# A change to a kernel

A Trainium2 kernel in raw Bass. Each change is traced through the code before it is run; then its result is given, and at the end why.

## The inputs

From the reference program:

~~~python
D_MODEL = 1024
BATCH = 1
SEQ = 512
DEPTH = 2
HEAD_DIM = 64
GRID_W = 64
ROPE_THETA = 10000.0
EPS = 1e-6
BLOCK = 128
NEG = -1e30
WIN_HEADS = 4
WIN_KV = 2
WIN_RADIUS = 128
AX_HEADS = 4
AX_KV = 2
DIL_HEADS = 4
DIL_KV = 2
DIL_PATTERNS = ((128, 1), (512, 4), (2048, 16))
MLA_HEADS = 4
MLA_Q_RANK = 256
MLA_KV_RANK = 128
MLA_NOPE = 64
MLA_ROPE = 32
MLA_V = 64
N_GROUPS = 4
GROUP_W = 4 * HEAD_DIM
MIX_WIDTH = N_GROUPS * GROUP_W
IN_SIZES = (WIN_HEADS * HEAD_DIM, WIN_KV * HEAD_DIM, WIN_KV * HEAD_DIM,
            AX_HEADS * HEAD_DIM, AX_KV * HEAD_DIM, AX_KV * HEAD_DIM,
            DIL_HEADS * HEAD_DIM, DIL_KV * HEAD_DIM, DIL_KV * HEAD_DIM,
            MLA_Q_RANK, MLA_KV_RANK, MLA_ROPE)
IN_COLS = sum(IN_SIZES)
PEER_KEYS = 128
PEER_N = PEER_KEYS * PEER_KEYS
PEER_HEADS = 8
PEER_DK = 256
PEER_TOPK = 16
PEER_CHUNK = 128
kernel_name = "hybrid_parallel_heads_peer_encoder"
_drawn_inputs = setup_inputs
def setup_inputs(seed: int = 0) -> dict:
    key = jax.random.key(seed)
    ks = jax.random.split(key, 18)
    f32 = jnp.float32
    def nrm(k, shape, scale):
        return jax.random.normal(k, shape, f32) * scale
    def gain(k, shape):
        return 1.0 + 0.05 * jax.random.normal(k, shape, f32)
    return {
        'x': nrm(ks[0], (BATCH, SEQ, D_MODEL), 1.0),
        'g_mix': gain(ks[1], (DEPTH, D_MODEL)),
        'w_in': nrm(ks[2], (DEPTH, D_MODEL, IN_COLS), D_MODEL ** -0.5),
        'win_sink': nrm(ks[3], (DEPTH, WIN_HEADS), 0.5),
        'ax_q_norm': gain(ks[4], (DEPTH, HEAD_DIM)),
        'ax_k_norm': gain(ks[5], (DEPTH, HEAD_DIM)),
        'mla_q_norm': gain(ks[6], (DEPTH, MLA_Q_RANK)),
        'mla_kv_norm': gain(ks[7], (DEPTH, MLA_KV_RANK)),
        'mla_w_uq': nrm(ks[8], (DEPTH, MLA_Q_RANK, MLA_HEADS * (MLA_NOPE + MLA_ROPE)), MLA_Q_RANK ** -0.5),
        'mla_w_ukv': nrm(ks[9], (DEPTH, MLA_KV_RANK, MLA_HEADS * (MLA_NOPE + MLA_V)), MLA_KV_RANK ** -0.5),
        'g_group': gain(ks[10], (DEPTH, N_GROUPS, GROUP_W)),
        'w_out': nrm(ks[11], (DEPTH, MIX_WIDTH, D_MODEL), MIX_WIDTH ** -0.5),
        'g_ffn': gain(ks[12], (DEPTH, D_MODEL)),
        'peer_w_q': nrm(ks[13], (DEPTH, D_MODEL, PEER_HEADS * PEER_DK), D_MODEL ** -0.5),
        'peer_sub_keys': nrm(ks[14], (DEPTH, PEER_HEADS, 2, PEER_KEYS, PEER_DK // 2), (PEER_DK // 2) ** -0.5),
        'peer_u': nrm(ks[15], (DEPTH, PEER_N, D_MODEL), D_MODEL ** -0.5),
        'peer_v': nrm(ks[16], (DEPTH, PEER_N, D_MODEL), PEER_HEADS ** -0.5),
        'g_final': gain(ks[17], (D_MODEL,)),
    }
def setup_inputs(seed=0):
    import zlib
    import numpy as np
    out = dict(_drawn_inputs(seed))
    spreads = {}
    factors = {'win_sink': 8.0}
    for name, (base, spread) in spreads.items():
        noise = np.random.default_rng([zlib.crc32(name.encode()), seed]).standard_normal(out[name].shape)
        drawn = base * np.exp(spread * noise) if base else spread * noise
        out[name] = __import__('jax').numpy.asarray(drawn.astype(out[name].dtype))
    for name, factor in factors.items():
        out[name] = (out[name] * factor).astype(out[name].dtype)
    return out
~~~

## The kernel

This version passes the check below. Parts that the changes do not touch are left out, as marked.

~~~python
from contextlib import ExitStack
import concourse.bass as bass
from concourse import mybir
ALU = mybir.AluOpType
ACT = mybir.ActivationFunctionType
AX = mybir.AxisListType
F32 = mybir.dt.float32
U32 = mybir.dt.uint32
I32 = mybir.dt.int32
P = 128
SEQ, D = 512, 1024
DEPTH = 2
NT = SEQ // P
KD = D // P
EPS = 1e-6
HD = 64
NH = 4
GROUP_W = NH * HD
ZW = 3 * 512 + 256 + 128 + 32
GRP = 512
Z_CQ, Z_CKV, Z_KR = 1536, 1792, 1920
QKH = 6
MQ = 96
ZCH, ZC = 4, ZW // 4
# ... lines 25 to 30 left out
R = 8
# ... lines 32 to 38 left out
NQ0 = 4
QB = HC // NQ0
ROUTES = NT + 2
HEADS = [(g, h) for g in (0, 2, 1, 3) for h in range(NH)]
UNITS = len(HEADS) * NT
MASKED = 2 * NH * NT
AHEAD = 3
BANKS = 3
# ... lines 47 to 53 stand in the diff
def psum_jobs():
    jobs = []
    def two(kind, n, start=0):
        for i in range(n):
            jobs.append(((kind, i), "ACT" if (i + start) % 2 == 0 else "DVE"))
    two("hT", KD)
    two("z", ZCH * NT)
    def qk(i):
        g, h = HEADS[i]
        jobs.append((("qT", i), "ACT"))
        if g == 3 or h % 2 == 0:
            jobs.append((("kT", i), "DVE"))
    qk(0)
    for u in range(UNITS):
        if u % NT == 0 and u // NT + 1 < len(HEADS):
            qk(u // NT + 1)
        if u == MLA_AT:
            two("cT", 3, 1)
        elif u == MLA_AT + 1:
# ... lines 73 to 80 stand in the diff
                jobs.append((("q0", i), "ACT"))
        else:
            kind, t = step
            for i in (2 * t, 2 * t + 1):
                jobs.append(((kind, i), "ACT" if kind == "hT2" else "DVE"))
    for i in range(HC):
        jobs.append((("qry", i), "ACT"))
    return jobs
# ... lines 89 to 93 left out
COUNT = {"ACT": 0, "DVE": 0}
# ... lines 95 to 97 left out
def trunk(nc, x, w_in, w_out, w_q, w_uq, w_ukv, subk, peer_u, peer_v, g_mix, g_ffn, g_group, g_final, g_c, g_qk,
          sink, rope, rope_m, masks, out):
    with ExitStack() as ctx:
        def sb(name, shape, dt=F32):
            return ctx.enter_context(nc.sbuf_tensor(name, shape, dt))
        def sem(name):
            return ctx.enter_context(nc.semaphore(name))
        X = sb("X", [P, NT, D])
        H = sb("H", [P, NT, D])
        HT = sb("HT", [P, KD, SEQ])
        WB = sb("WB", [P, WQ_SLOTS * D])
        QRY = sb("QRY", [P, HC, SEQ])
        SH = sb("SH", [P, NT * ZW + 3 * NT * SEQ])
        GA = sb("GA", [P, D])
        GG = sb("GG", [P, D])
        GC = sb("GC", [P, 384])
        GQK = sb("GQK", [P, 2, HD])
        SK = sb("SK", [P, NH])
        ROPE = sb("ROPE", [P, 4, NT, HD])
        ROPM = sb("ROPM", [P, 2, NT, 32])
        ID = sb("ID", [P, P])
# ... lines 119 to 122 left out
        SS = sb("SS", [P, 32])
        RST = sb("RST", [P, 32])
        NSK = sb("NSK", [P, NH])
# ... lines 126 to 128 left out
        SE = sb("SE", [P, 2, NT])
        QT = sb("QT", [P, 2, SEQ])
        KT = sb("KT", [P, 2, SEQ])
        BK = ctx.enter_context(nc.psum_tensor("BK", [P, 8, 512], F32))
        hflat = H[:].rearrange("p t d -> p (t d)")
        QU_AT, KC_AT = 0, NT * NH * MQ
        QU = hflat[:, 0:NT * NH * MQ].rearrange("p (t n) -> p t n", t=NT)
        KC = hflat[:, NT * NH * MQ:2 * NT * NH * MQ].rearrange("p (t h n) -> p t h n", t=NT, h=NH)
# ... lines 137 to 154 stand in the diff
            return SH[:, place[0] - n:place[0]]
        SUBK = shared(2048).rearrange("p (a n) -> p a n", a=HC)
        QST = shared(2048).rearrange("p (a n) -> p a n", a=HC)
        HCUR = shared(D)
        ACC = shared(D)
        DIAG = shared(NDIAG * P).rearrange("p (n m) -> p n m", n=NDIAG)
        S12 = shared(HC * TOPK).rearrange("p (a k) -> p a k", a=HC)
        I12 = shared(HC * TOPK).bitcast(U32).rearrange("p (a k) -> p a k", a=HC)
# ... lines 163 to 180 left out
        assert place[0] <= NT * ZW + 3 * NT * SEQ
        WZ_AT = [R * D, 0, KD * ZC, R * D]
        WZ = [WB[:, a:a + KD * ZC].rearrange("p (k n) -> p k n", k=KD) for a in WZ_AT]
        WO = qflat[:, 0:KD * D].rearrange("p (k n) -> p k n", k=KD)
        WQ = [WB[:, i * D:(i + 1) * D].rearrange("p (k n) -> p k n", k=KD) for i in range(WQ_SLOTS)]
        RING = [WB[:, i * D:(i + 1) * D] for i in range(R)]
        OUT = BK[:, 7, :].rearrange("p (t n) -> p t n", t=NT)
        SC = BK[:, 0:4, :].rearrange("p b (a n) -> p (b a) n", n=PK)
        YV = BK[:, 4:6, :].rearrange("p b n -> p (b n)")
# ... lines 190 to 196 left out
        psum_full = sem("psum_full")
        act_free, dve_free = sem("act_free"), sem("dve_free")
        act_sq, dve_var, act_rt = sem("act_sq"), sem("dve_var"), sem("act_rt")
        h_ready, c_ready = sem("h_ready"), sem("c_ready")
        qkd_ready, b_ready, ac_ready = sem("qkd_ready"), sem("b_ready"), sem("ac_ready")
        s_full, s_max, p_ready, y_ready = sem("s_full"), sem("s_max"), sem("p_ready"), sem("y_ready")
        o_full, o_free = sem("o_full"), sem("o_free")
# ... lines 204 to 212 left out
        def bank(name):
            return 4 + INDEX[name] % BANKS
        def freed(eng, l, name):
            s = act_free if ENG[name] == "ACT" else dve_free
            eng.wait_ge(s, l * COUNT[ENG[name]] + ORD[name] + 1)
        def full(eng, l, name):
            eng.wait_ge(psum_full, l * NJ + INDEX[name] + 1)
        block = ctx.enter_context(nc.Block())
        @block.sync
        def _(sp):
            sp.dma_start(X[:], x[0].rearrange("(t p) d -> p t d", p=P)).then_inc(ld_x, 16)
# ... lines 224 to 228 left out
            sp.dma_start(WB[:, WZ_AT[0]:WZ_AT[0] + KD * ZC], w_in[0, 0]).then_inc(ld_wz[0], 16)
            with sp.Fori(0, DEPTH) as l:
                sp.wait_ge(layer_open, l + 1)
                for c in (1, 2):
                    sp.dma_start(WB[:, WZ_AT[c]:WZ_AT[c] + KD * ZC], w_in[l, c]).then_inc(ld_wz[c], 16)
                sp.dma_start(GG[:], g_group[bass.ds(l, 1)].broadcast_to([P, D])).then_inc(ld_attn, 16)
# ... lines 235 to 237 left out
                sp.dma_start(SK[:], sink[bass.ds(l, 1)].broadcast_to([P, NH])).then_inc(ld_attn, 16)
# ... lines 239 to 242 left out
                full(sp, l, ("z", NT - 1))
                sp.dma_start(WB[:, WZ_AT[3]:WZ_AT[3] + KD * ZC], w_in[l, 3]).then_inc(ld_wz[3], 16)
                full(sp, l, ("z", ZCH * NT - 1))
                for i in range(WQ_SLOTS):
                    s = (i + R) % WQ_SLOTS
                    sp.dma_start(WB[:, s * D:(s + 1) * D], w_q[l, i]).then_inc(ld_wq[i], 16)
                sp.wait_ge(h_ready, l * 2 * NT + NT)
# ... lines 250 to 256 stand in the diff
                    s = (i + R) % WQ_SLOTS
                    sp.dma_start(WB[:, s * D:(s + 1) * D], w_q[l, i]).then_inc(ld_wq[i], 16)
                nxt = sp.snap((l + 1) % DEPTH)
                sp.wait_ge(h_ready, (l + 1) * 2 * NT)
                sp.dma_start(GA[:], g_mix[bass.ds(nxt, 1)].broadcast_to([P, D])).then_inc(ld_ga, 16)
                for i in range(HC - QB):
                    full(sp, l, ("qry", i))
                    s = R + i % QB
                    sp.dma_start(WB[:, s * D:(s + 1) * D], w_q[l, i]).then_inc(ld_wq[i], 16)
                full(sp, l, ("qry", HC - 1))
                sp.dma_start(WB[:, WZ_AT[0]:WZ_AT[0] + KD * ZC], w_in[nxt, 0]).then_inc(ld_wz[0], 16)
            sp.wait_ge(layer_open, DEPTH + 1)
            sp.wait_ge(ld_ga, DEPTH * 32 + 16)
            sp.wait_ge(ld_wz[0], (DEPTH + 1) * 16)
            sp.dma_start(GA[:], g_final.broadcast_to([P, D])).then_inc(ld_gf, 16)
            for t in range(NT):
                sp.wait_ge(h_ready, DEPTH * 2 * NT + t + 1)
# ... lines 274 to 276 left out
        def _(pool):
            dve_need, pe_need = pool.alloc_register("dve_need"), pool.alloc_register("pe_need")
            u_need, v_need = pool.alloc_register("u_need"), pool.alloc_register("v_need")
            nc.gpsimd.memset(ID[:], 0.0)
            pool.drain()
            nc.gpsimd.affine_select(out=ID[:], in_=ID[:], compare_op=ALU.not_equal, fill=1.0, base=0,
# ... lines 283 to 289 left out
            with pool.Fori(0, DEPTH) as l:
                for g in (0, 2):
                    last = NT if g == 0 else ZCH * NT
                    freed(pool, l, ("z", last - 2))
                    freed(pool, l, ("z", last - 1))
                    zz = Z[:, :, g * GRP:g * GRP + QKH * HD].rearrange("p t (h n) -> p t h n", n=HD)
# ... lines 296 to 298 left out
                    nc.gpsimd.tensor_tensor(sc[:, :, :, 0:32], zz[:, :, :, 32:64], sin[:, :, :, 0:32], ALU.mult)
                    nc.gpsimd.tensor_tensor(sc[:, :, :, 32:64], zz[:, :, :, 0:32], sin[:, :, :, 32:64], ALU.mult)
                    pool.drain()
                    nc.gpsimd.tensor_tensor(zz, zz, cos, ALU.mult)
                    pool.drain()
                    nc.gpsimd.tensor_tensor(zz, zz, sc, ALU.add).then_inc(ac_ready, 1)
                    pool.drain()
# ... lines 306 to 334 left out
        def _(pe):
            pe.wait_ge(ident_done, 1)
            pe.wait_ge(ld_const, 16 * 6)
            with pe.Fori(0, DEPTH) as l:
                def begin(name):
                    i = INDEX[name]
                    if i >= BANKS:
                        freed(pe, l, JOBS[i - BANKS][0])
                    return BK[:, bank(name), :]
                def transpose_tokens(kind, src, ready):
                    for k in range(KD):
                        b = begin((kind, k))
                        for t in range(NT):
                            if k == 0:
                                ready(t)
                            ins = nc.tensor.transpose(b[:, t * P:(t + 1) * P], src(t, k), ID[:])
                        ins.then_inc(psum_full, 1)
                def transposed(kind):
                    freed(pe, l, (kind, KD - 2))
                    freed(pe, l, (kind, KD - 1))
# ... lines 355 to 357 left out
                for c in range(ZCH):
                    pe.wait_ge(ld_wz[c], (l + 1) * 16)
                    for t in range(NT):
# ... lines 361 to 365 left out
                        ins.then_inc(psum_full, 1)
                pe.wait_ge(ld_attn, (l + 1) * 16 * 8)
                def latents_turned():
                    pe.wait_ge(c_ready, l + 1)
                    pe.wait_ge(ac_ready, (l + 1) * 2)
                    for k in range(3):
# ... lines 372 to 375 left out
                        ins.then_inc(psum_full, 1)
                def latent_queries():
                    freed(pe, l, ("cT", 0))
                    freed(pe, l, ("cT", 1))
                    for t in range(NT):
# ... lines 381 to 384 left out
                        ins.then_inc(psum_full, 1)
                def latent_keys():
                    freed(pe, l, ("cT", 2))
                    for t in range(NT):
                        b = begin(("kv", t))
                        nc.tensor.matmul(b, CT[:, 2, t * P:(t + 1) * P], WUKV, start=True, stop=True)\
                            .then_inc(psum_full, 1)
                def queries(i):
                    g, h = HEADS[i]
# ... lines 394 to 400 left out
                    b = begin(("qT", i))
                    for t in range(NT):
                        q = QU_AT + (t * NH + h) * MQ
                        src = hflat[:, q:q + P] if g == 3 else Z[:, t, g * GRP + h * HD:g * GRP + h * HD + P]
                        ins = nc.tensor.transpose(b[:, t * P:(t + 1) * P], src, ID[:])
                    ins.then_inc(psum_full, 1)
                    if ("kT", i) in INDEX:
                        b = begin(("kT", i))
                        for t in range(NT):
                            c = g * GRP + GROUP_W + h // 2 * HD
                            k = KC_AT + (t * NH + h) * MQ
                            src = hflat[:, k:k + P] if g == 3 else Z[:, t, c:c + P]
                            ins = nc.tensor.transpose(b[:, t * P:(t + 1) * P], src, ID[:])
                        ins.then_inc(psum_full, 1)
                def scores(u):
                    i, t = u // NT, u % NT
                    g, h = HEADS[i]
                    w = MQ if g == 3 else P
                    keys = KTM[:, h % 2, :] if g == 3 else KT[:, (h // 2) % 2, :]
                    if t == 0:
                        freed(pe, l, ("qT", i))
                        if ("kT", i) in INDEX:
                            freed(pe, l, ("kT", i))
                    if u >= NT:
                        if HEADS[(u - NT) // NT][0] in (0, 2):
# ... lines 426 to 429 left out
                    nc.tensor.matmul(BK[:, t, ks], QT[0:w, i % 2, t * P:(t + 1) * P], keys[:, ks],
                                     start=True, stop=True).then_inc(s_full, 1)
                def turn(u):
                    pe.wait_ge(p_ready, l * UNITS + u + 1)
                    b = begin(("pT", u))
                    for kt in key_tiles(u):
                        ins = nc.tensor.transpose(b[:, kt * P:(kt + 1) * P], PR[:, u % NT, kt * P:(kt + 1) * P], ID[:])
                    ins.then_inc(psum_full, 1)
                def product(u):
                    i, t = u // NT, u % NT
                    g, h = HEADS[i]
                    freed(pe, l, ("pT", u))
                    if t == 0:
                        pe.wait_ge(o_free, l * len(HEADS) + i + 1)
                    for kt in key_tiles(u):
                        c = g * GRP + GROUP_W + 2 * HD
                        v = VD[:, kt, h // 2 * P:h // 2 * P + P] if g == 3 else Z[:, kt, c:c + P]
# ... lines 447 to 452 stand in the diff
                for u in range(UNITS):
                    if u % NT == 0 and u // NT + 1 < len(HEADS):
                        queries(u // NT + 1)
                    if u + AHEAD < UNITS:
# ... lines 457 to 469 stand in the diff
                        b = begin(("out", 2 * t + n))
                        for k in range(KD):
                            ins = nc.tensor.matmul(b, HT[:, k, t * P:(t + 1) * P], WO[:, k, n * 512:(n + 1) * 512],
                                                   start=(k == 0), stop=(k == KD - 1))
                        ins.then_inc(psum_full, 1)
                def norm_turned(t):
                    for n in range(2):
                        b = begin(("hT2", 2 * t + n))
                        if n == 0:
                            pe.wait_ge(h_ready, l * 2 * NT + NT + t + 1)
                        for m in range(KD // 2):
                            k = n * KD // 2 + m
                            ins = nc.tensor.transpose(b[:, m * P:(m + 1) * P], H[:, t, k * P:(k + 1) * P], ID[:])
                        ins.then_inc(psum_full, 1)
# ... lines 484 to 487 left out
                def first_queries():
                    freed(pe, l, ("hT2", 0))
                    freed(pe, l, ("hT2", 1))
                    for i in range(NQ0):
                        b = begin(("q0", i))
                        for m in range(QB):
                            a = i * QB + m
                            pe.wait_ge(ld_wq[a], l * (32 if a < HC - QB else 16) + 16)
                            for k in range(KD):
                                ins = nc.tensor.matmul(b[:, m * P:(m + 1) * P], WQ[(a + R) % WQ_SLOTS][:, k, :],
                                                       HT[:, k, 0:P], start=(k == 0), stop=(k == KD - 1))
                        ins.then_inc(psum_full, 1)
                        if i == 2:
                            pe.wait_ge(ld_sub, (l + 1) * 16)
                            freed(pe, l, ("q0", 1))
                            key_scores(range(HC // 2))
                    freed(pe, l, ("q0", 3))
                    key_scores(range(HC // 2, HC))
                for step in OUT_STEPS:
                    if step[0] == "out":
                        project(step[1])
                    elif step[0] == "hT2":
                        norm_turned(step[1])
                    else:
                        first_queries()
                freed(pe, l, ("hT2", 2 * NT - 2))
                freed(pe, l, ("hT2", 2 * NT - 1))
                for i in range(HC):
                    a = (i + HC - QB) % HC
                    b = begin(("qry", i))
                    if i >= QB:
                        pe.wait_ge(ld_wq[a], (l + 1) * 32)
                    for k in range(KD):
                        ins = nc.tensor.matmul(b[:, 0:SEQ - P], WQ[R + i % QB][:, k, :], HT[:, k, P:SEQ],
                                               start=(k == 0), stop=(k == KD - 1))
                    ins.then_inc(psum_full, 1)
# ... lines 524 to 545 left out
        def _(act):
            def copy_out(l, name, dst, src):
                full(act, l, name)
                nc.scalar.copy(dst, src).then_inc(act_free, 1)
            def square_sums(l, n):
                for t in range(NT):
                    nc.scalar.activation(H[:, t, :], X[:, t, :], ACT.Square, accum_out=SS[:, t:t + 1]).then_inc(act_sq, 1)
            def root(l, n, cols, at=0):
                act.wait_ge(dve_var, l * ROOTS + n + 1)
                nc.scalar.activation(RST[:, at:at + cols], SS[:, at:at + cols], ACT.Sqrt).then_inc(act_rt, 1)
            act.wait_ge(ld_x, 16)
            act.wait_ge(ident_done, 1)
            with act.Fori(0, DEPTH) as l:
                act.wait_ge(layer_open, l + 1)
                square_sums(l, 0)
                root(l, 0, NT)
                for k in range(0, KD, 2):
                    copy_out(l, ("hT", k), HT[:, k, :], BK[:, bank(("hT", k)), :])
                for i in range(0, ZCH * NT, 2):
                    c, t = i // NT, i % NT
                    copy_out(l, ("z", i), Z[:, t, c * ZC:(c + 1) * ZC], BK[:, bank(("z", i)), 0:ZC])
                    if i == 2 * NT + 2:
                        root(l, 1, LATENTS)
                def latents(u):
                    if u == MLA_AT:
                        copy_out(l, ("cT", 1), CT[:, 1, :], BK[:, bank(("cT", 1)), :])
                    if u == MLA_AT + 1:
                        for t in range(0, NT, 2):
                            copy_out(l, ("qu", t), QU[:, t, :], BK[:, bank(("qu", t)), 0:NH * MQ])
                    if u == MLA_AT + 2:
                        for t in range(0, NT, 2):
                            kv = BK[:, bank(("kv", t)), :].rearrange("p (h n) -> p h n", h=NH)
                            full(act, l, ("kv", t))
                            nc.scalar.copy(KC[:, t, :, 0:HD], kv[:, :, 0:HD])
                            nc.scalar.copy(VD[:, t, :].rearrange("p (h n) -> p h n", h=NH), kv[:, :, HD:2 * HD])\
                                .then_inc(act_free, 1)
                def queries(i):
                    w = MQ if HEADS[i][0] == 3 else P
                    scale = {0: 1.0, 1: HD ** -0.5, 2: 1.0, 3: MQ ** -0.5}[HEADS[i][0]]
                    full(act, l, ("qT", i))
                    nc.scalar.activation(QT[0:w, i % 2, :], BK[0:w, bank(("qT", i)), :], ACT.Copy, scale=scale)\
                        .then_inc(act_free, 1)
                def probs(u):
                    i, t = u // NT, u % NT
                    g, h = HEADS[i]
                    act.wait_ge(s_max, l * UNITS + u + 1)
                    if u >= NT:
                        full(act, l, ("pT", u - NT))
                    bias = NM[:, i % 2, t:t + 1]
                    rows = RS[:, i % 2, t:t + 1]
                    if g in (0, 2):
                        ks = slice(key_tiles(u)[0] * P, (key_tiles(u)[-1] + 1) * P)
                        ins = nc.scalar.activation(PR[:, t, ks], PR[:, t, ks], ACT.Exp, bias=bias, scale=-1.0,
                                                   accum_out=rows)
                    else:
                        ins = nc.scalar.activation(PR[:, t, :], BK[:, t, :], ACT.Exp, bias=bias, accum_out=rows)
# ... lines 602 to 607 stand in the diff
                    probs(u)
                for u in range(UNITS):
                    if u % NT == 0 and u // NT + 1 < len(HEADS):
                        queries(u // NT + 1)
                    if u + AHEAD - 1 < UNITS:
                        probs(u + AHEAD - 1)
# ... lines 614 to 635 stand in the diff
                                 BK[:, bank(("hT2", 2 * t + n)), :].rearrange("p (k n) -> p k n", n=P))
                second_norm(0)
                norm_out(0)
                for i in range(NQ0):
                    copy_out(l, ("q0", i), QST[:, i * QB:(i + 1) * QB, :].rearrange("p a n -> p (a n)"),
                             BK[:, bank(("q0", i)), :])
                def queries_out(n):
                    for i in n:
                        copy_out(l, ("qry", i), QRY[:, (i + HC - QB) % HC, P:SEQ],
                                 BK[:, bank(("qry", i)), 0:SEQ - P])
# ... lines 646 to 657 left out
                act.drain()
                with act.Fori(0, NT) as t:
# ... lines 660 to 669 left out
                    for s in range(SLOTS):
# ... lines 671 to 674 left out
                        nc.scalar.activation(DIAG[:, n % NDIAG, :], ID[:], ACT.Copy,
# ... lines 676 to 679 left out
            act.wait_ge(layer_open, DEPTH + 1)
            square_sums(DEPTH, 0)
            act.wait_ge(dve_var, DEPTH * ROOTS + 1)
            nc.scalar.activation(RST[:, 0:NT], SS[:, 0:NT], ACT.Sqrt).then_inc(act_rt, 1)
        @block.vector
        def _(dve):
            v = nc.vector
            def arrived():
                v.tensor_copy(TICK[:], LOFF[:])
                dve.drain()
            def copy_out(l, name, dst, src):
                full(dve, l, name)
                v.tensor_copy(dst, src).then_inc(dve_free, 1)
            def variances(widths, at=0):
                for cols, width in widths:
                    ins = v.tensor_scalar(SS[:, at:at + cols], SS[:, at:at + cols], 1.0 / width, EPS, ALU.mult, ALU.add)
                    at += cols
                ins.then_inc(dve_var, 1)
            def inverse(l, n, cols, at=0):
                dve.wait_ge(act_rt, l * ROOTS + n + 1)
                v.reciprocal(RST[:, at:at + cols], RST[:, at:at + cols])
                dve.drain()
            def normalise(l):
                dve.wait_ge(act_sq, l * (2 * NT + 1) + NT)
                variances([(NT, D)])
                inverse(l, 0, NT)
                for t in range(NT):
                    v.scalar_tensor_tensor(H[:, t, :], X[:, t, :], RST[:, t:t + 1], GA[:], ALU.mult, ALU.mult)\
                        .then_inc(h_ready, 1)
            v.memset(LOFF[:], 0.0)
            v.memset(KT[:], 0.0)
            v.memset(NSK[:], 0.0).then_inc(used_dve, 2)
            v.memset(NM[:], 0.0).then_inc(used_pe, 2 * PE_PER_HALF)
            v.memset(RI[:], 0.0).then_inc(v_taken, 1)
            v.memset(RS[:], 0.0).then_inc(o_free, 1)
            v.memset(SS[:], 0.0).then_inc(layer_open, 1)
# ... lines 716 to 719 left out
            dve.drain()
            with dve.Fori(0, DEPTH) as l:
                dve.wait_ge(ld_ga, l * 32 + 16)
                normalise(l)
                for k in range(1, KD, 2):
                    copy_out(l, ("hT", k), HT[:, k, :], BK[:, bank(("hT", k)), :])
                zb = Z[:, :, GRP:GRP + QKH * HD]
                zbh = zb.rearrange("p t (h n) -> p t h n", n=HD)
                zc = Z[:, :, Z_CQ:Z_CQ + 384]
                sh = SCR_B.rearrange("p t (h n) -> p t h n", n=HD)
                def b_squares():
                    freed(dve, l, ("z", 2 * NT - 2))
                    v.tensor_tensor(SCR_B, zb, zb, ALU.mult)
                    dve.drain()
                    v.tensor_reduce(SS[:, 0:LATENTS].rearrange("p (t h) -> p t h", t=NT), sh, AX.X, ALU.add)
                    dve.drain()
                    variances([(LATENTS, HD)])
                def b_norm():
                    inverse(l, 1, LATENTS)
                    rb = RST[:, 0:LATENTS].rearrange("p (t h) -> p t h", t=NT).unsqueeze(3)\
                        .broadcast_to([P, NT, QKH, HD])
                    v.tensor_tensor(zbh, zbh, rb, ALU.mult)
                    dve.drain()
                    for a, (h0, h1) in enumerate(((0, NH), (NH, QKH))):
                        gain = GQK[:, a, :].unsqueeze(1).unsqueeze(1).broadcast_to([P, NT, h1 - h0, HD])
                        v.tensor_tensor(zbh[:, :, h0:h1, :], zbh[:, :, h0:h1, :], gain, ALU.mult)
                def b_swapped():
                    for r in range(2):
                        for a, b in ((0, 16), (16, 0)):
                            o, i = 32 * r + a, 32 * r + b
                            v.tensor_tensor(sh[:, :, :, o:o + 16], zbh[:, :, :, i:i + 16],
                                            ROPE[:, 3, :, o:o + 16].unsqueeze(2).broadcast_to([P, NT, QKH, 16]), ALU.mult)
                def b_rotary():
                    v.tensor_tensor(zbh, zbh, ROPE[:, 2].unsqueeze(2).broadcast_to([P, NT, QKH, HD]), ALU.mult)
                    dve.drain()
                    v.tensor_tensor(zbh, zbh, sh, ALU.add).then_inc(b_ready, 1)
                dve.wait_ge(ld_attn, (l + 1) * 16 * 8)
                v.tensor_scalar(NSK[:], SK[:], -1.0, None, ALU.mult)
                for i in range(1, ZCH * NT, 2):
                    c, t = i // NT, i % NT
                    copy_out(l, ("z", i), Z[:, t, c * ZC:(c + 1) * ZC], BK[:, bank(("z", i)), 0:ZC])
                    if i > 2 * NT:
                        dve.drain()
                        (b_squares, b_norm, b_swapped, b_rotary)[(i - 2 * NT) // 2]()
                dve.drain()
# ... lines 765 to 784 left out
                def latent_keys():
                    for t in range(1, NT, 2):
                        kv = BK[:, bank(("kv", t)), :].rearrange("p (h n) -> p h n", h=NH)
                        full(dve, l, ("kv", t))
                        v.tensor_copy(KC[:, t, :, 0:HD], kv[:, :, 0:HD])
                        v.tensor_copy(VD[:, t, :].rearrange("p (h n) -> p h n", h=NH), kv[:, :, HD:2 * HD])\
                            .then_inc(dve_free, 1)
                qr = QU.rearrange("p t (h n) -> p t h n", n=MQ)
                kr = Z[:, :, Z_KR:Z_KR + 32]
                sq = SCR_M[:, :, 0:128].rearrange("p t (h n) -> p t h n", n=32)
                sk = SCR_M[:, :, 128:160]
                def d_swapped():
                    freed(dve, l, ("kv", NT - 2))
                    for a, b in ((0, 16), (16, 0)):
                        v.tensor_tensor(sq[:, :, :, a:a + 16], qr[:, :, :, 64 + b:80 + b],
                                        ROPM[:, 1, :, a:a + 16].unsqueeze(2).broadcast_to([P, NT, NH, 16]), ALU.mult)
                        v.tensor_tensor(sk[:, :, a:a + 16], kr[:, :, b:b + 16], ROPM[:, 1, :, a:a + 16], ALU.mult)
                def d_cosines():
                    v.tensor_tensor(qr[:, :, :, 64:96], qr[:, :, :, 64:96],
                                    ROPM[:, 0].unsqueeze(2).broadcast_to([P, NT, NH, 32]), ALU.mult)
                    v.tensor_tensor(kr, kr, ROPM[:, 0], ALU.mult)
                def d_sums():
                    v.tensor_tensor(qr[:, :, :, 64:96], qr[:, :, :, 64:96], sq, ALU.add)
                    for h in range(NH):
                        ins = v.tensor_tensor(KC[:, :, h, HD:MQ], kr, sk, ALU.add)
                    ins.then_inc(qkd_ready, 1)
                between = {0: c_squares, 1: c_sums, 2: lambda: variances([(4, 256), (4, 128)], LATENTS),
                           6: lambda: inverse(l, 2, 8, LATENTS), 8: c_norm,
                           MLA_AT: latents_turned, MLA_AT + 1: latent_queries, MLA_AT + 2: latent_keys,
                           MLA_AT + 4: d_swapped, MLA_AT + 5: d_cosines, MLA_AT + 6: d_sums}
                def keys(i):
                    if ("kT", i) in INDEX:
                        g, h = HEADS[i]
                        w = MQ if g == 3 else HD
                        dst = KTM[:, h % 2, :] if g == 3 else KT[0:HD, (h // 2) % 2, :]
                        copy_out(l, ("kT", i), dst, BK[0:w, bank(("kT", i)), :])
                def maxima(u):
                    i, t = u // NT, u % NT
                    g, h = HEADS[i]
                    nm = NM[:, i % 2, t:t + 1]
                    if u >= NT:
                        full(dve, l, ("pT", u - NT))
                    dve.wait_ge(s_full, l * UNITS + u + 1)
                    if g in (0, 2):
                        ks = slice(key_tiles(u)[0] * P, (key_tiles(u)[-1] + 1) * P)
                        arrived()
                        v.tensor_tensor_reduce(out=PR[:, t, ks], in0=BK[:, t, ks], in1=MASK[g // 2][:, t, ks],
                                               scale=-HD ** -0.5, scalar=NSK[:, h:h + 1] if g == 0 else -LOWEST,
                                               op0=ALU.add, op1=ALU.min, accum_out=nm).then_inc(s_max, 1)
                    else:
                        v.tensor_reduce(nm, BK[:, t, :], AX.X, ALU.max, negate=True).then_inc(s_max, 1)
                def output(i):
                    g, h = HEADS[i]
                    dve.wait_ge(p_ready, l * UNITS + (i + 1) * NT)
                    if g == 0:
                        v.tensor_tensor(RS[:, i % 2, :], RS[:, i % 2, :], SE[:, i % 2, :], ALU.add)
                        dve.drain()
                    v.reciprocal(RI[:, i % 2, :], RS[:, i % 2, :])
                    dve.drain()
                    dve.wait_ge(o_full, l * UNITS + (i + 1) * NT)
# ... lines 845 to 850 stand in the diff
                for u in range(UNITS):
                    if u % NT == 0 and u // NT + 1 < len(HEADS):
                        keys(u // NT + 1)
                    if u + AHEAD < UNITS:
                        maxima(u + AHEAD)
                    if u in between:
# ... lines 857 to 862 stand in the diff
                        ks = slice(key_tiles(u)[0] * P, (key_tiles(u)[-1] + 1) * P)
                        copy_out(l, ("pT", u), PT[:, u % 3, ks], BK[:, bank(("pT", u)), ks])
# ... lines 865 to 892 stand in the diff
                residual(1)
                dve.wait_ge(ld_ga, (l + 1) * 32)
                second_variance(0)
                second_norm(0)
                def route_steps(h0=0, h1=PH):
                    lists, heads, hs = range(2 * h0, 2 * h1), range(h0, h1), slice(h0, h1)
                    halves = (slice(0, 8), slice(8, 16))
# ... lines 900 to 920 left out
                    def all_sums():
                        v.tensor_tensor(sums, s12[:, :, 0, :].unsqueeze(3).broadcast_to(full4),
                                        s12[:, :, 1, :].unsqueeze(2).broadcast_to(full4), ALU.add)
# ... lines 924 to 942 left out
                    def pick(c):
                        v.tensor_tensor(ONE[c][:, hs], ONE[c][:, hs], i12[:, :, c, :].unsqueeze(2).broadcast_to(full4),
                                        ALU.mult)
                    def add_up(c):
                        v.tensor_reduce(ISEL[:, c, hs], ONE[c][:, hs], AX.X, ALU.add)
# ... lines 948 to 964 left out
                def gates(n):
                    dve.wait_ge(ge_ready, l * (NT + 1) + n + 1)
                    v.tensor_reduce(GSUM, GE, AX.X, ALU.add)
                    dve.drain()
                    v.reciprocal(GSUM, GSUM)
                    dve.drain()
                    v.tensor_tensor(GATE, GE, GSUM.unsqueeze(2).broadcast_to([P, PH, TOPK]), ALU.mult)
                    dve.drain()
                for half in range(2):
                    dve.wait_ge(sc_full, l * ROUTES + half + 1)
                    arrived()
                    for step in route_steps(half * PH // 2, (half + 1) * PH // 2):
                        step()
                        dve.drain()
                v.tensor_scalar(IDXV, EIDX, LOFF[:, 0:1], None, ALU.add).then_inc(idxv_ready, 1)
# ... lines 980 to 984 left out
                def tile(t, T, rows, aside):
                    dve.drain()
                    dve.wait_ge(h_staged, l * (NT + 1) + t + 1)
                    for s in range(SLOTS):
# ... lines 989 to 991 left out
                        v.tensor_tensor_reduce(out=RING[s % R], in0=RING[s % R], in1=HCUR, scale=1.0, scalar=0.0,
                                               op0=ALU.mult, op1=ALU.add, accum_out=ADOT[:, s:s + 1]).then_inc(used_dve, 1)
                    dve.drain()
                    v.memset(ACC, 0.0).then_inc(u_done, 1)
                    dve.wait_ge(gelu_done, T + 1)
                    v.tensor_tensor(WGT, AGELU, GATE.rearrange("p h k -> p (h k)"), ALU.mult).then_inc(w_ready, 1)
                    steps = route_steps()
                    for s in range(HALF - 1, SLOTS, HALF):
                        dve.drain()
                        dve.wait_ge(slot[s % R], rows + (SLOTS // R + s // R + 1) * 16)
                        v.scalar_tensor_tensor(ACC, RING[s % R], WGT[:, s:s + 1], ACC, ALU.mult, ALU.add)\
# ... lines 1003 to 1009 left out
                    dve.drain()
                    dve.wait_ge(used_pe, T * PE_SLOTS + PE_SLOTS + 2 * PE_PER_HALF)
                    v.tensor_scalar(IDXV, EIDX, LOFF[:, 0:1], None, ALU.add).then_inc(idxv_ready, 1)
                    xt = X[:, bass.ds(t, 1), :].rearrange("p a d -> p (a d)")
                    v.tensor_tensor(ACC, ACC, YV, ALU.add).then_inc(v_taken, 1)
                    dve.drain()
                    v.tensor_tensor(xt, xt, ACC, ALU.add)
                    gates(t + 1)
                tile(0, l * NT, l * (NT * USES * 16), aside)
                with dve.Fori(1, NT) as t:
                    T = dve.snap(l * NT + t)
                    tile(t, T, dve.snap(T * (USES * 16)), {})
                v.tensor_scalar(LOFF[:], LOFF[:], float(NEXP), None, ALU.add)
# ... lines 1023 to 1029 stand in the diff
            dve.drain()
            for t in range(NT):
                v.scalar_tensor_tensor(H[:, t, :], X[:, t, :], RST[:, t:t + 1], GA[:], ALU.mult, ALU.mult)\
                    .then_inc(h_ready, 1)
def shape_constants():
    import numpy as np
    f = np.float32
    def angles(pos, dim):
# ... lines 1038 to 1053 left out
def kernel(**inputs):
# ... lines 1055 to 1060 left out
    def blocks(w, n):
        k = w.shape[1] // P
        return w.reshape(DEPTH, k, P, n, -1).transpose(0, 3, 2, 1, 4).reshape(DEPTH, n, P, -1)
    feeds = {
        "x": a["x"], "w_in": blocks(a["w_in"], ZCH), "w_out": blocks(a["w_out"], 1)[:, 0],
        "w_q": blocks(a["peer_w_q"], HC), "w_uq": blocks(a["mla_w_uq"], 1)[:, 0], "w_ukv": a["mla_w_ukv"],
        "subk": a["peer_sub_keys"].reshape(DEPTH, HC, PK, P).transpose(0, 3, 1, 2).reshape(DEPTH, P, HC * PK),
        "peer_u": a["peer_u"], "peer_v": a["peer_v"], "g_mix": a["g_mix"], "g_ffn": a["g_ffn"],
        "g_group": a["g_group"].reshape(DEPTH, D), "g_final": a["g_final"].reshape(1, D),
# ... lines 1070 to 1084 left out
~~~

## The check

Each version is built for the chip and then run in the instruction-level simulator with its race detector on. The run must end, and the outputs must be finite and agree with the reference within bounds. A version can fail by a data race, a semaphore race, a deadlock, NaN or inf, wrong values, a read of memory that it has not written, or a refusal by the build. The simulator fills memory that was never written with NaN and refuses most reads of bytes that still belong to an earlier tile.

## Change 1, to the kernel above

~~~diff
--- before.py
+++ after.py
@@ -47,7 +47,15 @@
 MLA_AT = 13
 LATENTS = 32 - 8
 OUT_STEPS = [("out", 0), ("hT2", 0), ("q0",), ("out", 1), ("out", 2), ("hT2", 1), ("out", 3), ("hT2", 2), ("hT2", 3)]
-ROOTS = 8
+ROOTS = 3 + 4 + NT
+SUMS_OF_SQUARES = 2 * NT + 4
+GROUP_STEPS = {2: "squares", 4: "variance", 5: "root", 7: "norm", 10: "turn"}
+def group_step(u):
+    p, step = u // (NH * NT) - 1, GROUP_STEPS.get(u % (NH * NT))
+    return (step, p) if p >= 0 else (None, p)
+def group_blocks(p):
+    g = HEADS[p * NH][0]
+    return 2 * g, 2 * g + 1
 def key_tiles(u):
     g, t = HEADS[u // NT][0], u % NT
     return range(max(0, t - 1), min(NT, t + 2)) if g == 0 else range(NT)
@@ -73,8 +81,12 @@
             two("qu", NT)
         elif u == MLA_AT + 2:
             two("kv", NT)
+        if group_step(u)[0] == "turn":
+            a, b = group_blocks(group_step(u)[1])
+            jobs += [(("yT", a), "ACT"), (("yT", b), "DVE")]
         jobs.append((("pT", u), "ACT" if u % 2 else "DVE"))
-    two("yT", KD)
+    a, b = group_blocks(3)
+    jobs += [(("yT", a), "ACT"), (("yT", b), "DVE")]
     for step in OUT_STEPS:
         if step[0] == "q0":
             for i in range(NQ0):
@@ -137,18 +149,18 @@
         VD = hflat[:, 2 * NT * NH * MQ:2 * NT * NH * MQ + NT * GROUP_W].rearrange("p (t n) -> p t n", t=NT)
         scr = HT[:].rearrange("p k s -> p (k s)")
         SCR_M = scr[:, 0:NT * 384].rearrange("p (t n) -> p t n", t=NT)
-        SQ = scr[:, 0:NT * NT * GROUP_W].rearrange("p (t g n) -> p t g n", t=NT, g=4)
+        SQ = scr[:, 3072:4096].rearrange("p (t n) -> p t n", t=NT)
         qflat = QRY[:].rearrange("p a s -> p (a s)")
         MASK = [qflat[:, i * 2048:(i + 1) * 2048].rearrange("p (t s) -> p t s", t=NT) for i in range(2)]
         WUQ = qflat[:, 4096:4096 + 768].rearrange("p (k n) -> p k n", k=2)
         WUKV = qflat[:, 4864:4864 + 512]
-        KTM = scr[0:MQ, 2048:3072].rearrange("p (b s) -> p b s", b=2)
         Z = SH[:, 0:NT * ZW].rearrange("p (t n) -> p t n", t=NT)
         PR = SH[:, NT * ZW:NT * ZW + 2048].rearrange("p (t s) -> p t s", t=NT)
         PT = SH[:, NT * ZW + 2048:NT * ZW + 3584].rearrange("p (b s) -> p b s", b=3)
         CT = SH[:, NT * ZW + 3584:NT * ZW + 5120].rearrange("p (b s) -> p b s", b=3)
         SCR_B = SH[:, NT * ZW:NT * ZW + NT * 384].rearrange("p (t n) -> p t n", t=NT)
         SCR_P = SH[:, NT * ZW + 3584:NT * ZW + 3584 + NT * 384].rearrange("p (t n) -> p t n", t=NT)
+        KTM = SH[0:MQ, NT * ZW + 3584:NT * ZW + 4608].rearrange("p (b s) -> p b s", b=2)
         place = [0]
         def shared(n):
             place[0] += n
@@ -250,7 +262,7 @@
                 sp.dma_start(GA[:], g_ffn[bass.ds(l, 1)].broadcast_to([P, D])).then_inc(ld_ga, 16)
                 full(sp, l, ("pT", MASKED - 1))
                 sp.dma_start(qflat[:, 0:KD * D], w_out[l]).then_inc(ld_wo, 16)
-                full(sp, l, ("yT", KD - 1))
+                full(sp, l, ("yT", group_blocks(3)[1]))
                 sp.dma_start(SH[:, 0:HC * PK], subk[l]).then_inc(ld_sub, 16)
                 full(sp, l, ("q0", 0))
                 for i in range(WQ_SLOTS, HC):
@@ -447,6 +459,14 @@
                         ins = nc.tensor.matmul(OUT[:, t, :], PT[:, u % 3, kt * P:(kt + 1) * P], v,
                                                start=(kt == key_tiles(u)[0]), stop=(kt == key_tiles(u)[-1]))
                     ins.then_inc(o_full, 1)
+                def group_turned(p):
+                    pe.wait_ge(y_ready, l * 4 + p + 1)
+                    for k in group_blocks(p):
+                        b = begin(("yT", k))
+                        for t in range(NT):
+                            c = k // 2 * GRP + k % 2 * P
+                            ins = nc.tensor.transpose(b[:, t * P:(t + 1) * P], Z[:, t, c:c + P], ID[:])
+                        ins.then_inc(psum_full, 1)
                 queries(0)
                 for u in range(AHEAD):
                     scores(u)
@@ -457,13 +477,15 @@
                         scores(u + AHEAD)
                     if MLA_AT <= u < MLA_AT + 3:
                         (latents_turned, latent_queries, latent_keys)[u - MLA_AT]()
+                    if group_step(u)[0] == "turn":
+                        group_turned(group_step(u)[1])
                     turn(u)
                     if u > 0:
                         product(u - 1)
                 product(UNITS - 1)
-                transpose_tokens("yT", lambda t, k: Z[:, t, k // 2 * GRP + k % 2 * P:k // 2 * GRP + k % 2 * P + P],
-                                 lambda t: pe.wait_ge(y_ready, l + 1) if t == 0 else None)
-                transposed("yT")
+                group_turned(3)
+                for k in group_blocks(3):
+                    freed(pe, l, ("yT", k))
                 pe.wait_ge(ld_wo, (l + 1) * 16)
                 def project(t):
                     for n in range(2):
@@ -602,6 +624,19 @@
                     if g == 0 and t == NT - 1:
                         ins = nc.scalar.activation(SE[:, i % 2, :], NM[:, i % 2, :], ACT.Exp, bias=SK[:, h:h + 1])
                     ins.then_inc(p_ready, 1)
+                def group(step, p):
+                    if step == "squares":
+                        act.wait_ge(o_free, l * len(HEADS) + (p + 1) * NH + 1)
+                        z = HEADS[p * NH][0] * GRP
+                        for t in range(NT):
+                            ins = nc.scalar.activation(SQ[:, t, :], Z[:, t, z:z + GROUP_W], ACT.Square,
+                                                       accum_out=SS[:, 4 * p + t:4 * p + t + 1])
+                        ins.then_inc(act_sq, 1)
+                    if step == "root":
+                        root(l, 3 + p, 4, 4 * p)
+                    if step == "turn":
+                        k = group_blocks(p)[0]
+                        copy_out(l, ("yT", k), HT[:, k, :], BK[:, bank(("yT", k)), :])
                 act.wait_ge(ld_attn, (l + 1) * 16 * 8)
                 queries(0)
                 for u in range(AHEAD - 1):
@@ -614,22 +649,18 @@
                     if u == 4:
                         root(l, 2, 8, LATENTS)
                     latents(u)
+                    group(*group_step(u))
                     if u % 2:
                         if u >= 3:
                             act.wait_ge(o_full, l * UNITS + u - 2)
                         ks = slice(key_tiles(u)[0] * P, (key_tiles(u)[-1] + 1) * P)
                         copy_out(l, ("pT", u), PT[:, u % 3, ks], BK[:, bank(("pT", u)), ks])
-                act.wait_ge(o_free, (l + 1) * len(HEADS) + 1)
-                for g in range(4):
-                    ins = nc.scalar.activation(SQ[:, :, g, :], Z[:, :, g * GRP:g * GRP + GROUP_W], ACT.Square)
-                ins.then_inc(act_sq, 1)
-                root(l, 3, 16)
-                for k in range(0, KD, 2):
-                    copy_out(l, ("yT", k), HT[:, k, :], BK[:, bank(("yT", k)), :])
+                for step in ("squares", "root", "turn"):
+                    group(step, 3)
                 def second_norm(t):
                     freed(act, l, ("out", 2 * t + 1))
                     nc.scalar.activation(H[:, t, :], X[:, t, :], ACT.Square, accum_out=SS[:, t:t + 1]).then_inc(act_sq, 1)
-                    root(l, 4 + t, 1, t)
+                    root(l, 7 + t, 1, t)
                 def norm_out(t):
                     for n in range(2):
                         copy_out(l, ("hT2", 2 * t + n), HT[:, n * KD // 2:(n + 1) * KD // 2, t * P:(t + 1) * P],
@@ -845,6 +876,21 @@
                     half = (h % 2 if g == 3 else h // 2) * HD
                     v.tensor_tensor(Z[:, :, g * GRP + h * HD:g * GRP + (h + 1) * HD], OUT[:, :, half:half + HD],
                                     RI[:, i % 2, :].unsqueeze(2).broadcast_to([P, NT, HD]), ALU.mult).then_inc(o_free, 1)
+                def group(step, p):
+                    g = HEADS[p * NH][0]
+                    if step == "variance":
+                        dve.wait_ge(act_sq, l * SUMS_OF_SQUARES + NT + p + 1)
+                        variances([(4, GROUP_W)], 4 * p)
+                    if step == "norm":
+                        inverse(l, 3 + p, 4, 4 * p)
+                        for t in range(NT):
+                            zo = Z[:, t, g * GRP:g * GRP + GROUP_W]
+                            ins = v.scalar_tensor_tensor(zo, zo, RST[:, 4 * p + t:4 * p + t + 1],
+                                                         GG[:, g * GROUP_W:(g + 1) * GROUP_W], ALU.mult, ALU.mult)
+                        ins.then_inc(y_ready, 1)
+                    if step == "turn":
+                        k = group_blocks(p)[1]
+                        copy_out(l, ("yT", k), HT[:, k, :], BK[:, bank(("yT", k)), :])
                 keys(0)
                 for u in range(AHEAD):
                     maxima(u)
@@ -857,6 +903,8 @@
                         dve.drain()
                         between[u]()
                         dve.drain()
+                    if group_step(u)[0]:
+                        group(*group_step(u))
                     if u % 2 == 0:
                         if u >= 3:
                             dve.wait_ge(o_full, l * UNITS + u - 2)
@@ -865,28 +913,17 @@
                     if u % NT == 0 and u > 0:
                         output(u // NT - 1)
                 output(len(HEADS) - 1)
-                dve.wait_ge(act_sq, l * (2 * NT + 1) + NT + 1)
-                v.tensor_reduce(SS[:, 0:16].rearrange("p (t g) -> p t g", t=NT), SQ, AX.X, ALU.add)
-                dve.drain()
-                variances([(16, GROUP_W)])
-                inverse(l, 3, 16)
-                for t in range(NT):
-                    for g in range(4):
-                        zo = Z[:, t, g * GRP:g * GRP + GROUP_W]
-                        ins = v.scalar_tensor_tensor(zo, zo, RST[:, 4 * t + g:4 * t + g + 1],
-                                                     GG[:, g * GROUP_W:(g + 1) * GROUP_W], ALU.mult, ALU.mult)
-                ins.then_inc(y_ready, 1)
-                for k in range(1, KD, 2):
-                    copy_out(l, ("yT", k), HT[:, k, :], BK[:, bank(("yT", k)), :])
+                for step in ("variance", "norm", "turn"):
+                    group(step, 3)
                 def residual(n):
                     xs = X[:, n // 2, n % 2 * 512:n % 2 * 512 + 512]
                     full(dve, l, ("out", n))
                     v.tensor_tensor(xs, xs, BK[:, bank(("out", n)), :], ALU.add).then_inc(dve_free, 1)
                 def second_variance(t):
-                    dve.wait_ge(act_sq, l * (2 * NT + 1) + NT + 1 + t + 1)
+                    dve.wait_ge(act_sq, l * SUMS_OF_SQUARES + NT + 4 + t + 1)
                     variances([(1, D)], t)
                 def second_norm(t):
-                    inverse(l, 4 + t, 1, t)
+                    inverse(l, 7 + t, 1, t)
                     v.scalar_tensor_tensor(H[:, t, :], X[:, t, :], RST[:, t:t + 1], GA[:], ALU.mult, ALU.mult)\
                         .then_inc(h_ready, 1)
                 residual(0)
@@ -1023,7 +1060,7 @@
                 dve.drain()
                 v.memset(NSK[:], 0.0).then_inc(layer_open, 1)
             dve.wait_ge(ld_gf, 16)
-            dve.wait_ge(act_sq, DEPTH * (2 * NT + 1) + NT)
+            dve.wait_ge(act_sq, DEPTH * SUMS_OF_SQUARES + NT)
             v.tensor_scalar(SS[:, 0:NT], SS[:, 0:NT], 1.0 / D, EPS, ALU.mult, ALU.add).then_inc(dve_var, 1)
             dve.wait_ge(act_rt, DEPTH * ROOTS + 1)
             v.reciprocal(RST[:, 0:NT], RST[:, 0:NT])
~~~

### Trace

1. The hunks in order.
   - Constants: `ROOTS` becomes 11, with `SUMS_OF_SQUARES` 12, `GROUP_STEPS` and two helpers.
   - `psum_jobs`: the eight `yT` jobs split into four pairs.
   - Views: `SQ` shrinks to `scr[:, 3072:4096]`. `KTM` moves from HT to SH at NT*ZW+3584.
   - SP: the SUBK load waits on block `group_blocks(3)[1]`.
   - PE: `group_turned` is added, and the final transposes and `transposed("yT")` are replaced.
   - ACT: `group` is added, the tail is replaced, and the second roots move to 7+t.
   - DVE: `group` is added, the tail is replaced, and the `act_sq` and root numbers change.
   - Final norm: the `act_sq` target changes.

2. Helpers by hand. `HEADS` runs groups 0, 2, 1, 3, so 16 units make one group. For u=0..15, p is -1 and the step is None. For p=0 the steps fall at u=18, 20, 21, 23, 26; for p=1 at 34, 36, 37, 39, 42; for p=2 at 50, 52, 53, 55, 58. `group_blocks` gives (0,1), (4,5), (2,3), (6,7). All eight blocks occur once, ACT taking the even ones and DVE the odd ones.

3. Job order against the engines. At u=26 the list has yT0, yT1, pT26. PE runs scores(29), `group_turned(0)`, turn(26), which agrees. ACT runs probs(28), then `group`, and skips pT26. DVE runs maxima(29), `group`, then pT26. At u=42 and 58 the pattern repeats. The last pair follows pT63 in the list and `product(UNITS - 1)` in PE. ORD therefore follows each engine's program order.

4. Can the three rotating banks block at u=26? The jobs are qT7, pT24, pT25, yT0, yT1, pT26; head 7 has odd h, so it has no kT. yT0 needs qT7 freed (ACT u=24), yT1 needs pT24 freed (DVE u=24), and pT26 needs pT25 freed (ACT u=25). All of these precede the yT copies. DVE's maxima(29) needs s_full 30, issued by PE before `group_turned`. ACT's probs(28) needs s_max 29, from DVE u=25. No cycle there.

5. Can the statistics chain block? ACT at u=18 waits `o_free` >= 16l+5: the initial 1 plus outputs 0..3, the last at DVE u=16. That output needs o_full 16, given by product(15) in PE u=16. DVE at u=20 waits `act_sq` for ACT u=18, whose probs(20) needs s_max 21 from DVE u=17. ACT u=21 needs the variance of DVE u=20, and its probs(23) needs s_max 24, set earlier in that same DVE trip. DVE u=23 needs ACT u=21, and PE u=26 needs DVE u=23. Each points backwards.

6. Semaphore totals. `act_sq` per layer: 4 from `square_sums`, 4 groups, 4 second norms, total 12. Targets 12l+4+p+1 and 12l+8+t+1 follow that order, and the final target is 24+4=28. Roots per layer: 0, 1, 2, then 3..6, then 7..10, eleven of each of `dve_var` and `act_rt`. Root 2 runs at ACT u=4 with DVE variance u=2 and inverse u=6, all before u=18. `y_ready` rises 4 per layer against 4l+p+1. Each of these counts has one incrementing engine, so a threshold has one meaning.

7. SS and RST columns. Group p uses 4p..4p+3, up to 15; the latents use 24..31. The b statistics in 0..23 were used by DVE before its b_norm drained, long before u=18. ACT's four Square instructions write separate columns and only the last increments; the Trainium skill's PSUM page calls the ScalarE queue strict FIFO. Group 0's columns are reused at `second_norm(0)`, after residual work that follows the last group. `inverse` drains before RST serves as a pointer scalar, so the stale-scalar warning in the Trainium skill's VectorE page does not apply.

8. Layout of statistics. Formerly 4t+g indexed the column, now 4p+t, and both the ACT accumulator and the DVE norm use 4p+t. Each column is a sum over 256 elements, `variances([(4, GROUP_W)], 4 * p)` divides by 256, and the gain slice uses g rather than p. `accum_out` replaces the reduction of the squares, so the values agree.

9. In-place norm on Z. Group 0's normalised columns are 0..255. Query transposes of groups 2 and 1 read from g*512 to g*512+319, so none crosses a group. Their values come from g*512+384 onward. PE's last reads of a group's query columns precede o_full, which DVE's output waited for. `output` wrote these columns on DVE itself; `inverse` ends in a drain before the norm reads them. PE transposes only after `y_ready`.

10. HT overlays. `SQ` is HT blocks 6 and 7; `SCR_M` is floats 0..1535, blocks 0..2. ACT squares at u=18 overlap DVE's d_swapped..d_sums in time (u=17..19) but not in bytes. Does ACT overwrite block 0 while DVE reads `SCR_M`? The copy at u=26 waits `full`, which follows `y_ready` from DVE u=23, after d_sums and its drain. Squares for p=1 and p=2 hit blocks 6,7, which hold no output yet.

11. For p=3 the copies overwrite `SQ` itself. ACT's squares precede `act_sq`, the DVE variance and norm, `y_ready`, the transposes and `full`, so block 7 by DVE and block 6 by ACT both come afterwards. PE then waits freed for yT6 and yT7. Since ORD counts cumulate per engine, these two waits also cover blocks 0..5.

12. `KTM` at 3584..4607 overlays CT blocks 0 and 1; PT ends at 3583. CT 0,1 are read by `latent_queries` in PE u=14. The first KTM write is keys(12), DVE u=44, after many `full` waits on later PE work. Would HT have been unsafe? Old KTM at 2048..3071 was blocks 4,5, now filled at u=42, so the move removes that overlap. All 96 rows are written by `keys` before `scores` reads them through `freed`. Slot h%2 is rewritten at u=52 after maxima(51) saw s_full 52. Later overlays of SH start after the attention phase's PE work.

13. SUBK load into SH 0:2048 covers Z of token 0 and the start of token 1. It waits for yT7, the last transpose, and all earlier reads of Z precede it. WO goes to QRY after the masked heads, unchanged. GG is under the `ld_attn` wait made by DVE earlier.

14. Left-out lines could hold another user of `y_ready`, `act_sq` or HT; none is shown. Operands remain legal: ACT reads Z and writes SBUF, and DVE's scalar_tensor_tensor uses a [P,1] scalar.

15. Weighing: nothing printed fails. The riskiest new access is the ACT and DVE write of yT blocks into HT while it still serves as scratch; it closes through `y_ready` and `full(act, l, name)`, with blocks 6,7 filled last. The forecast is a pass.

Verdict before the run: it passes the check (chance of passing: 88 in 100).

### Result

The version failed with a data race.

~~~text
RaceCondition: Single-core race (core 0)
READ(SS) without proper synchronization with prior op WRITE(SS) which is Activation instruction #606, but this READ is only synchronized with Activation instructions through #605.
Prior Instruction I-4241 : ACT Activation out=[dt.float32@H_set+1024:[[4096, 128], [1, 1024]], dt.float32@SS_set+1:[[32, 128], [1, 1]]] in=[dt.float32@X_set+1024:[[4096, 128], [1, 1024]], 0, 1, 0] func=ActivationFunctionType.Square  update:S[act_sq]++1
Current Instruction I-5447 : DVE TensorScalarPtr wait:S[act_sq]>=R[DVE_tmp_5444] out=[dt.float32@SS_set:[[32, 128], [1, 4]]] in=[dt.float32@SS_set:[[32, 128], [1, 4]], 0.0009765625, 0.000001] op0=AluOpType.mult reverse0=False op1=AluOpType.add reverse1=False apply_transpose=False is_tensor_scalar_addr=False is_scalar_tensor_tensor=False is_tensor_tensor_scan=False negate_second_output=False  update:S[dve_var]++1
~~~

## Trying a fix

The message names a DVE TensorScalarPtr that scales `SS` columns 0..3 by 0.0009765625, or 1/1024, ordered after Activation #605 only; the unordered write is Square #606, into `SS` column 1. That is `variances([(NT, D)])` in `normalise`, whose wait still reads `l * (2 * NT + 1) + NT`. The change raised the `act_sq` increments from 9 to 12 a layer. In layer 1 the count opens at 12, and the stale target 13 is reached by the first of the four Squares; 16 is needed. Layer 0 is unharmed, since both forms give 4. Step 6 checked the group, second-norm and final targets but omitted this one. A repair can supply the new stride at this wait; no other printed `act_sq` wait keeps the old one.

~~~diff
--- before.py
+++ after.py
@@ -732,5 +732,5 @@
                 dve.drain()
             def normalise(l):
-                dve.wait_ge(act_sq, l * (2 * NT + 1) + NT)
+                dve.wait_ge(act_sq, l * SUMS_OF_SQUARES + NT)
                 variances([(NT, D)])
                 inverse(l, 0, NT)
~~~

The wait becomes 4 in layer 0 and 16 in layer 1, so all four Squares have completed before DVE reads their columns. `square_sums` supplies those increments after `layer_open` without needing anything from this DVE wait, so no deadlock is added. The remaining risk is a second fault in layer 1 or the tail that this race hid, or a stale count in left-out lines; the printed group, root and `HT` orderings hold, so a pass is likely. Chance of passing: 90 in 100.

The patched version passed the check.

The run confirms that the one changed threshold, 16 at l=1 in `normalise`, removes the race and that no second fault was hidden behind it in the check; the patched version was not run on a chip. The patch cures the fault. DVE now waits for exactly the four Squares whose sums it reads, so no overlap and no part of the change is given up. No other printed `act_sq` wait needs mending.

## Why change 1 failed

A read must be synchronized with the write that it depends on; the message applies that rule. Before the change the stride of 9 matched the increments, so the wait covered all four Squares in both layers. A chip would be exposed too: the Trainium skill's architecture overview states that engines synchronize only through semaphores, so DVE could scale stale sums, or ACT could overwrite scaled ones (not run).

The trace in hindsight. Step 6 went wrong. It counted 12 increments per layer correctly, then checked only "Targets 12l+4+p+1 and 12l+8+t+1" and the final 28. It concluded "Each of these counts has one incrementing engine, so a threshold has one meaning". Four kinds of DVE wait on `act_sq` are printed: `normalise`, `group`, `second_variance` and the one before the final norm. The first stands outside every hunk of the change, and no step visited it.

It was assumed that the diff had updated every user of the count. At l=0 both formulas give 4, so a check of the first layer alone could not show the slip.

Step 14 is false where it says of another user of `act_sq` that "none is shown": the wait in `normalise` is printed, and steps 6 and 14 both passed over it. Step 15's "nothing printed fails" falls with this. The recounted unit numbers of steps 2, 5 and 12 and the bank order of step 4 hold, and the patched version leaves them as they were.

To carry over. When a change alters how often a semaphore rises per loop trip, list every wait on that semaphore in the whole kernel, including unchanged lines, and evaluate each threshold at the second trip as well as the first.
